# A change to a kernel

A Trainium2 kernel in Tile. Each change is traced through the code before it is run; then its result is given, and at the end why.

## The inputs

From the reference program:

~~~python
D_MODEL = 1024
BATCH = 1
SEQ = 256
DEPTH = 2
MEM_TOKENS = 256
N_BRANCH = 4
BRANCH_DIM = 512
CONV_DIM = 512
CONV_WIDTH = 3
DSA_HEADS = 8
DSA_HEAD_DIM = 64
IDX_HEADS = 8
IDX_DIM = 64
TOPK_MAX = 256
Q_BLOCK = 128
HG_HEADS = 4
HG_DK = 128
HG_DV = 128
HG_CHUNK = 64
MEM_HEADS = 4
MEM_HEAD_DIM = 128
ROPE_THETA = 500000.0
ROT_DIM = DSA_HEAD_DIM // 4
FFN_DIM = ((8 * D_MODEL // 3 + 255) // 256) * 256
EPS = 1e-6
SPLIT_SIZES = (CONV_DIM, CONV_DIM, CONV_DIM,
               DSA_HEADS * DSA_HEAD_DIM, DSA_HEAD_DIM, DSA_HEAD_DIM,
               IDX_HEADS * IDX_DIM, IDX_DIM, IDX_HEADS,
               HG_HEADS * HG_DK, HG_HEADS * HG_DK, HG_HEADS * HG_DV, HG_HEADS * HG_DV,
               MEM_HEADS * MEM_HEAD_DIM,
               N_BRANCH * D_MODEL)
IN_COLS = sum(SPLIT_SIZES)
GRID_W = 64
CTX_LEN = 256
CHUNK = GRID_W
N_EVEN = (DEPTH + 1) // 2
N_ODD = DEPTH // 2
GDN_HEADS = 4
GDN_DK = 128
GDN_DV = 128
GDN_QK = GDN_HEADS * GDN_DK
SHORT_CONV = 3
def setup_inputs(seed=0):
    out = dict(first_inputs(seed))
    for name, value in second_inputs(seed + 1).items():
        if name != "x":
            out[name + "_2"] = value
    return out
def setup_inputs(seed=0):
    import zlib
    import numpy as np
    out = dict(_drawn_inputs(seed))
    spreads = {}
    factors = {'dsa_q_norm': 8.0,
     'dsa_k_norm': 8.0,
     'hgrn_lower_bounds': 4.127,
     'hgrn_out_norm': 5.352,
     'mem_norm': 8.0,
     'mem_q_norm': 8.0,
     'mem_k_norm': 8.0,
     'ctx_2': 3.241,
     'c_ctx_2': 5.3,
     'mod_b_2': 3.051,
     'norm1_w_2': 8.0,
     'norm2_w_2': 8.0,
     'gdn_a_log_2': 3.087,
     'gdn_norm_w_2': 8.0,
     'gla_gate_w_2': 3.795,
     'gla_gate_b_2': 8.0,
     'gla_norm_w_2': 8.0,
     'hy_pos_w1_2': 4.086,
     'hy_pos_b1_2': 8.0,
     'hy_pos_w2_2': 3.466,
     'hy_pos_b2_2': 8.0,
     'hy_pos_w3_2': 3.66,
     'hy_pos_b3_2': 8.0,
     'hy_freq_2': 8.0,
     'hy_filt_out_2': 3.42,
     'final_norm_w_2': 2.803}
    for name, (base, spread) in spreads.items():
        noise = np.random.default_rng([zlib.crc32(name.encode()), seed]).standard_normal(out[name].shape)
        drawn = base * np.exp(spread * noise) if base else spread * noise
        out[name] = jnp.asarray(drawn.astype(out[name].dtype))
    for name, factor in factors.items():
        out[name] = (out[name] * factor).astype(out[name].dtype)
    return out
~~~

## The kernel

This version passes the check below. Parts that the changes do not touch are left out, as marked.

~~~python
import math
from contextlib import ExitStack, contextmanager
from itertools import chain
import numpy as np
import concourse.bass as bass
import concourse.tile as tile
from concourse import mybir
F32 = mybir.dt.float32
F32R = mybir.dt.float32r
I32 = mybir.dt.int32
U32 = mybir.dt.uint32
AF = mybir.ActivationFunctionType
OP = mybir.AluOpType
AX = mybir.AxisListType
D = 1024
S = 256
# ... lines 17 to 36 left out
def _constants():
# ... lines 38 to 40 left out
    lo = i % 64
    same = ch[:, None] == ch[None, :]
    parts = []
    def add(name, a):
        a = np.asarray(a, f).reshape(128, -1)
        o = sum(p.shape[1] for p in parts)
        CST_COLS[name] = (o, a.shape[1])
        parts.append(a)
    add("ident", np.eye(128))
    add("ones", np.ones((128, 128)))
    add("tri0", same & (i[:, None] <= i[None, :]))
# ... lines 52 to 57 stand in the diff
    neg = np.zeros((128, 256), f)
    neg[:, 128:] = np.where(i[None, :] <= i[:, None], 0.0, NEG)
    add("causal", neg)
    rot = np.zeros((128, 128), f)
    for r in range(2):
        for a in range(8):
            rot[64 * r + 8 + a, 64 * r + a] = -1.0
            rot[64 * r + a, 64 * r + 8 + a] = 1.0
    add("rot", rot)
    add("ind64", np.stack([ch == 0, ch == 1], 1))
    inv = (f(1.0) / (f(500000.0) ** (np.arange(0, 16, 2, dtype=f) / f(16)))).astype(f)
# ... lines 69 to 77 left out
def _constants2():
# ... lines 79 to 83 left out
    def add(name, a):
        a = np.asarray(a, f).reshape(128, -1)
        o = sum(p.shape[1] for p in parts)
        CST2_COLS[name] = (o, a.shape[1])
        parts.append(a)
# ... lines 89 to 94 left out
    for b in (16, 32):
        for d in range(2):
            half = (j // b) % 2
            cols = j[half == d]
            add(f"lm{b}_{d}", (cols[None, :] // (2 * b) == lo[:, None] // (2 * b)) & ((lo[:, None] // b) % 2 != d))
# ... lines 100 to 136 left out
for _name, _n in PARAMS:
    P_COLS[_name] = sum(max(abs(m), 1) for _, m in PARAMS[:len(P_COLS)])
NP = sum(max(abs(m), 1) for _, m in PARAMS)
# ... lines 140 to 152 left out
TILE_AT = {}
for _name, _tiles in TILES.items():
    _o = 0
    for _key, _pieces in _tiles:
        _n = sum(w for _, w in _pieces)
        TILE_AT[_name, _key] = (_o, _n)
        _o += ROWS.get(_name, D) * _n
def _unit(cols):
    return (KU, 256) if cols > 128 else (2 * KU, 128)
def layout(inputs):
    out = {}
    cols = []
    for name, n in PARAMS:
        v = inputs[name].reshape(-1)
        if n > 0:
            cols.append(v.reshape(n, 128))
        elif n < 0:
            cols.append(np.tile(v.reshape(-n, 64), (1, 2)))
        else:
            cols.append(np.concatenate([v, np.zeros(64, v.dtype)])[None])
    out["params"] = np.ascontiguousarray(np.concatenate(cols, 0).T)
    for name in ("x", "mem", "ctx_2"):
        out[name + "_T"] = np.ascontiguousarray(inputs[name][0].reshape(S, KT, 128).transpose(2, 1, 0)).reshape(128, KT * S)
    for name, tiles in TILES.items():
        w = inputs[name]
        w = w.reshape((-1,) + w.shape[-2:])
        parts = []
        for _, pieces in tiles:
            cut = [w[:, :, c:c + n] if c is not None else np.zeros(w.shape[:2] + (n,), w.dtype) for c, n in pieces]
            t = cut[0] if len(cut) == 1 else np.concatenate(cut, 2)
            step = 256 if name == "mod_w_2" else _unit(t.shape[2])[0] * 128
            for r in range(0, t.shape[1], step):
                u = t[:, r:r + step]
                u = u.reshape(u.shape[0], -1, 128, u.shape[2]).transpose(0, 2, 1, 3)
                parts.append(u.reshape(u.shape[0], -1))
# ... lines 188 to 191 left out
        self.tiles = tiles
# ... lines 193 to 196 left out
        self.h, self.l, self.n, self.pb, self.lp = h, l, n, pb, lp
class K:
# ... lines 199 to 201 left out
        self.bank, self.mmbank = "aux", "mm"
# ... lines 203 to 209 left out
        self.ps = es.enter_context(tc.tile_pool(name="ps", bufs=4, space=bass.MemoryType.PSUM))
# ... lines 211 to 225 left out
    def finish(self):
        for _ in self.bg or ():
# ... lines 228 to 233 left out
        return self.ps.tile([128, 512], F32, tag="mm", bufs=MMB, name="mm")
    def aux(self):
        return self.ps.tile([128, 512], F32, tag=self.bank, bufs=AXB[self.bank], name="aux")
    @contextmanager
    def banks(self, tag):
        was, self.bank = self.bank, tag
        yield
        self.bank = was
# ... lines 242 to 244 left out
        self.wpool, self.wb, self.mmbank, self.bank = lp, wb, bank, bank
        yield
        self.wpool, self.wb, self.mmbank, self.bank = was
    def c(self, name):
        o, n = CST_COLS[name]
        return self.cst[:, o:o + n]
    def setup(self):
        nc, A = self.nc, self.A
        self.cst = self.const.tile([128, CST.shape[1]], F32, name="cst")
        self.ident = self.c("ident")
        self.ones = self.c("ones")
# ... lines 256 to 264 left out
    def later(self, *dst):
        for t in dst:
# ... lines 267 to 279 left out
    def rstd(self, src, pt):
        nc = self.nc
        acc = None
        for k in range(KT):
# ... lines 284 to 289 left out
            if k >= NSQ - 1:
                for tb in range(2):
                    nc.tensor.matmul(pt[:, tb:tb + 1], sq[:, tb * 128:(tb + 1) * 128], self.ones[:, :1],
# ... lines 293 to 296 left out
    def rstd_bcast(self, src, r=None, bank="aux2"):
# ... lines 298 to 301 left out
        for tb in range(2):
            self.nc.tensor.matmul(pb[:, tb * 128:(tb + 1) * 128], r[:, tb:tb + 1].to_broadcast([128, 128]), self.ident,
                                  start=True, stop=True)
        return pb[:, :S]
    def ahead(self, src, g, lp, shift=None, parts=None):
# ... lines 307 to 309 left out
        if shift is not None:
            two = shift[:, :, None].to_broadcast([128, KT, 2])
            nc.vector.tensor_copy(uh[:, :, S:], two)
            nc.vector.tensor_tensor(ul[:, :, S:], two, uh[:, :, S:], OP.subtract)
# ... lines 314 to 317 left out
        return Ahead(uh, ul, n, lp.tile([128, S], F32, name="upb"), lp)
    def s_ahead(self, u, at, bank="mm", mws=((0, 128), (128, 128)), t=None):
# ... lines 320 to 336 left out
        for i, (p, (_, mw)) in enumerate(zip(ps, mws)):
# ... lines 338 to 341 left out
    def norm_ahead(self, u, src, bank="aux2"):
# ... lines 343 to 346 left out
    def norm_split(self, src, g, hh, hl, shift=None, r=None, bank="aux2", u=None):
# ... lines 348 to 360 left out
        self.nc.scalar.activation(hi, src, AF.Copy, scale=g)
        self.nc.vector.scalar_tensor_tensor(lo, src, g, hi, op0=OP.mult, op1=OP.subtract)
# ... lines 363 to 365 left out
    def weights(self, name, i, key, kt=KT):
        nc = self.nc
        units = {}
        o, cols = TILE_AT[name, key]
        src = self.A["t_" + name][i]
# ... lines 371 to 388 left out
        nc.tensor.matmul(ps, wh, xh, start=start, stop=False)
        nc.tensor.matmul(ps, wh, xl, start=False, stop=False)
        nc.tensor.matmul(ps, wl, xh, start=False, stop=stop)
    def s_tiles(self, ps, at, xh, xl, kt=KT, first=True, last=True, x0=0, mws=((0, 128), (128, 128)), k0=0):
# ... lines 393 to 462 left out
    def residual(self, k, ps, gcol=None):
# ... lines 464 to 469 left out
    def b1_setup(self):
# ... lines 471 to 496 left out
        for l in range(2):
            kv = self.b1_mem_kv(l, st, st, memh, meml, rm, None if l else ats)
# ... lines 499 to 540 left out
        for src, dst in ((lbv, lnlb), (oml, lnoml)):
# ... lines 542 to 565 left out
    def b1_mem_kv(self, l, lp, st, memh, meml, rm, at):
# ... lines 567 to 569 left out
        for i, ps in self.t_form("mem_w_kv", l, 0, 1024, memh, meml, at):
            dst = mk if i < 2 else mv
            for b in range(2):
                nc.scalar.activation(dst[:, b, (i % 2) * 256:(i % 2) * 256 + 256], ps[:, b * 256:(b + 1) * 256], AF.Copy,
                                     scale=rm[:, b:b + 1])
# ... lines 575 to 634 left out
    def br_b(self, l, hh, hl, lp, op):
# ... lines 636 to 640 left out
        for i, ps in self.s_form("w_in", l, O_DQ, 512, hh, hl):
# ... lines 642 to 648 left out
                    nc.tensor.matmul(pss[:, o:o + 2], sq[:, m, tb * 128:(tb + 1) * 128], self.c("ind64"), start=True,
                                     stop=True)
        at = self.weights("w_in", l, "k")
        ps = self.mm()
# ... lines 653 to 658 left out
            nc.tensor.matmul(pss[:, 16 + tb:17 + tb], sqk[:, tb * 128:(tb + 1) * 128], self.c("ind64")[:, 0:1],
                             start=True, stop=True)
# ... lines 661 to 671 left out
        at = self.weights("w_in", l, "v")
        ps = self.mm()
        self.s_tiles(ps, at, hh, hl, mws=((0, 72),))
# ... lines 675 to 684 left out
        for i, ps in self.s_form("w_in", l, O_IQ, 512, hh, hl):
# ... lines 686 to 691 left out
        for tb in range(2):
# ... lines 693 to 696 left out
            for jp in range(2):
                for u in range(2):
# ... lines 699 to 705 left out
                    nc.scalar.activation(rl[:, :, :ns], ps.rearrange("p (j s) -> p j s", j=2)[:, :, :ns], AF.Relu,
                                         scale=0.125)
# ... lines 708 to 723 left out
        for jp in range(2):
            py = self.aux()
            for u in range(2):
                r = slice(64 * u, 64 * u + 64)
                pT = lp.tile([128, 2, 2, S], F32, tag="bpT", bufs=2, name="bpT")
                for tb in range(2):
# ... lines 730 to 732 left out
                    pair = slice(hd[0], hd[1] + 1, 2)
# ... lines 734 to 739 left out
                    nc.vector.tensor_tensor(lv, ps.rearrange("p (j s) -> p j s", j=2)[:, :, :ns],
                                            bias[:, tb, None, :ns].to_broadcast(sh), OP.add)
# ... lines 742 to 744 left out
                    for jj, o in enumerate(hd):
                        nc.scalar.activation(lg[:, jj, :ns], lg[:, jj, :ns], AF.Exp, bias=nb[:, o:o + 1],
                                             scale=qs[:, o:o + 1], accum_out=sm[:, o:o + 1])
                    nc.vector.reciprocal(sm[:, pair], sm[:, pair])
                    nc.vector.tensor_tensor(lv, lv, sm[:, pair, None].to_broadcast(sh), OP.mult)
# ... lines 750 to 754 left out
                    nc.scalar.copy(pT[:, :, :tb + 1, tb * 128:(tb + 1) * 128],
# ... lines 756 to 762 left out
    def br_c(self, l, hh, hl, lp, op, first=None):
# ... lines 764 to 767 left out
    def br_c_pair(self, l, p, hh, hl, lp, bh, bl, first):
# ... lines 769 to 773 left out
        def silu2(dst, v):
            sg = lp.tile([128, 2, S], F32, tag="sg2", bufs=1, name="sg2")
            nc.scalar.activation(sg, v, AF.Tanh, scale=0.5)
            nc.vector.scalar_tensor_tensor(dst, sg, 1.0, v, op0=OP.add, op1=OP.mult)
        if first:
            z, hv = first
        else:
            z = lp.tile([128, 2, 256], F32, tag="cz", name="cz")
            hv = lp.tile([128, 2, 256], F32, name="chv")
            nc.scalar.copy(z, one(self.t_form("w_in", l, O_GF + c0, 256, hh, hl)))
            nc.scalar.copy(hv, one(self.t_form("w_in", l, O_GI + c0, 256, hh, hl)))
        hk = lp.tile([128, 2, 256], F32, name="chk")
        nc.scalar.activation(hk, z, AF.Sigmoid, scale=-1.0)
        lf = lp.tile([128, 2, 256], F32, name="clf")
        e = lp.tile([128, 2, 256], F32, name="ce")
        nc.vector.scalar_tensor_tensor(e, z, -1.0, z, op0=OP.mult, op1=OP.min)
        nc.scalar.activation(e, e, AF.Exp)
        nc.scalar.activation(e, e, AF.Ln, bias=1.0)
        nc.vector.scalar_tensor_tensor(lf, z, 0.0, e, op0=OP.min, op1=OP.subtract)
        if l == 1:
            lb = lp.tile([128, 3, 256], F32, name="clb")
            for i in range(3):
                nc.sync.dma_start(lb[:, i, :], self.lbd[i:i + 1, c0:c0 + 256].to_broadcast([128, 256]))
            def rows(i):
                return lb[:, None, i, :].to_broadcast([128, 2, 256])
            nc.vector.tensor_tensor(hk, hk, rows(0), OP.mult)
            nc.vector.tensor_tensor(lf, lf, rows(2), OP.add)
            nc.vector.tensor_tensor(z, lf, rows(1), OP.subtract)
            nc.vector.scalar_tensor_tensor(z, z, -1.0, z, op0=OP.mult, op1=OP.min)
            nc.scalar.activation(z, z, AF.Exp)
            nc.scalar.activation(z, z, AF.Ln, bias=1.0)
            nc.vector.tensor_tensor(lf, lf, rows(1), OP.max)
            nc.vector.tensor_tensor(lf, lf, z, OP.add)
# ... lines 807 to 810 left out
        e1 = lp.tile([128, 2, S], F32, name="ce1")
        e2 = lp.tile([128, 2, S], F32, name="ce2")
        e3 = lp.tile([128, 2, S], F32, name="ce3")
        ps = self.aux()
        for h in range(2):
            for tb in range(2):
                nc.tensor.matmul(ps[:, h * S + tb * 128:h * S + (tb + 1) * 128], lf[:, tb, h * 128:(h + 1) * 128],
# ... lines 818 to 821 left out
        nc.vector.tensor_tensor(e1.rearrange("p h (c t) -> p (h c) t", t=64), v, ref.to_broadcast([128, 8, 64]),
                                OP.subtract)
        nc.scalar.activation(e3, ps.rearrange(M2, m=2), AF.Exp)
        nc.scalar.activation(e2, e1, AF.Exp, scale=-1.0)
        nc.scalar.activation(e1, e1, AF.Exp)
        nc.vector.scalar_tensor_tensor(e1, e1, 0.5, hq, op0=OP.mult, op1=OP.mult)
        dl = lp.tile([128, 2, 4], F32, name="cdl")
        nc.vector.tensor_copy(dl, e3.rearrange("p h (c t) -> p h c t", t=64)[:, :, :, 63])
        nc.vector.scalar_tensor_tensor(e3, e3, 0.5, hq, op0=OP.mult, op1=OP.mult)
        ps = self.aux()
# ... lines 832 to 835 left out
        nc.vector.tensor_tensor(e2, e2, ps.rearrange(M2, m=2), OP.mult)
        ps = self.aux()
        for tb in range(2):
            nc.tensor.matmul(ps[:, tb * 256:(tb + 1) * 256], self.c("rev0"), lf[:, tb, :], start=True, stop=True)
        nc.scalar.activation(e, ps.rearrange(M2, m=2), AF.Exp)
        nc.vector.tensor_tensor(hk, hk, e, OP.mult)
        AT = lp.tile([128, 4, 64], F32, name="cAT")
        nc.vector.memset(AT, 0.0)
        ps = self.aux()
        for h in range(2):
            for c in range(4):
                u, tb = c % 2, c // 2
                o = (tb * 2 + h) * 64
                self.chunk_scores(ps, o, u, e2[:, h, c * 64:(c + 1) * 64], e1[:, h, c * 64:(c + 1) * 64], 0)
        self.masked(AT, ps[:, :256].rearrange("p (n t) -> p n t", t=64), 0)
        ST = lp.tile([128, 3, 2, 128], F32, name="cST")
        for c in range(3):
# ... lines 853 to 859 left out
            else:
                for h in range(2):
                    nc.vector.scalar_tensor_tensor(ST[:, c, h, :], ST[:, c - 1, h, :], dl[:, h, c:c + 1],
                                                   ps[:, h * 128:(h + 1) * 128], op0=OP.mult, op1=OP.add)
        on = lp.tile([128, 2, 256], F32, tag="cz", name="con")
        ss = lp.tile([128, 4], F32, name="css")
        for tb in range(2):
            po = self.aux()
            for h in range(2):
                for u in range(2):
                    c = 2 * tb + u
                    o = po[64 * u:64 * u + 64, h * 128:(h + 1) * 128]
                    nc.tensor.matmul(o, AT[64 * u:64 * u + 64, tb * 2 + h, :],
                                     hv[64 * u:64 * u + 64, tb, h * 128:(h + 1) * 128], start=True, stop=(c == 0))
                    if c:
                        nc.tensor.matmul(o, e3[:, h, c * 64:(c + 1) * 64], ST[:, c - 1, h, :], start=False, stop=True)
            nc.vector.tensor_copy(on[:, tb, :], po[:, :256])
# ... lines 877 to 882 left out
        ps = self.aux()
# ... lines 884 to 888 left out
        nc.vector.scalar_tensor_tensor(gg, ps.rearrange(M2, m=2), self.col("hgrn_out_norm", l), gg, op0=OP.mult,
                                       op1=OP.mult)
        self.tap(f"y_c{l}{p}", gg)
        self.split_scaled(gg, 0.5, bh[:, 2 * p:2 * p + 2, :], bl[:, 2 * p:2 * p + 2, :])
    def br_m(self, l, hh, hl, mkT, mv, lp, op):
# ... lines 894 to 896 left out
        for i, ps in self.s_form("w_in", l, O_MQ, 512, hh, hl):
# ... lines 898 to 900 left out
            nc.scalar.activation(q[:, 2 * i:2 * i + 2, :], v, AF.Copy, scale=self.col("mem_q_norm", l))
            for m in range(2):
                for tb in range(2):
                    o = tb * 4 + 2 * i + m
                    nc.tensor.matmul(pss[:, o:o + 1], sq[:, m, tb * 128:(tb + 1) * 128], self.ones[:, :1], start=True,
# ... lines 906 to 915 left out
        for h in range(4):
# ... lines 917 to 919 left out
            pair = slice(h, h + 5, 4)
# ... lines 921 to 928 left out
            for tb in range(2):
                o = tb * 4 + h
                nc.scalar.activation(p[:, tb, :], pv[:, tb, :], AF.Exp, bias=nb[:, o:o + 1], scale=qs[:, o:o + 1],
                                     accum_out=sm[:, o:o + 1])
            nc.vector.reciprocal(sm[:, pair], sm[:, pair])
            nc.vector.tensor_tensor(p, p, sm[:, pair, None].to_broadcast([128, 2, S]), OP.mult)
# ... lines 935 to 939 left out
            nc.scalar.copy(pT, pt.rearrange("p (b t) -> p b t", b=2))
# ... lines 941 to 946 left out
    def chunk_scores(self, ps, o, u, k, q, d):
        nc = self.nc
        full, part = (32, 0) if d == 0 else (0, 32)
        nc.tensor.matmul(ps[64 * u:64 * u + 64, o + full:o + full + 32], k, q[:, full:full + 32], start=True, stop=True)
        p = 64 * u + part
        nc.tensor.matmul(ps[p:p + 32, o + part:o + part + 32], k[:, part:part + 32], q[:, part:part + 32], start=True,
                         stop=True)
    def masked(self, dst, ps, d):
        nc = self.nc
        n = dst.shape[1]
        m = self.c(f"cm{d}").bitcast(U32)
        full, part = (32, 0) if d == 0 else (0, 32)
        nc.vector.copy_predicated(dst[:, :, full:full + 32], m[:, None, full:full + 32].to_broadcast([128, n, 32]),
                                  ps[:, :, full:full + 32])
        for u in range(2):
# ... lines 962 to 967 stand in the diff
        with self.pool(f"hp{l}") as hp:
            hh = hp.tile([128, KT, S], F32R, tag="hh", name="hh")
            hl = hp.tile([128, KT, S], F32R, tag="hl", name="hl")
            g = self.col("norm_mix", l * 8, 8)
            with self.pool(f"gp{l}") as gp:
                first = None
                if l:
                    first = [gp.tile([128, 2, 256], F32, tag="gate", bufs=2, name="gate") for _ in range(2)]
                    with self.pool("mu", "right") as up:
                        u = self.ahead(self.xT, g, up)
                        self.norm_ahead(u, self.xT)
                        for t, o in zip(first, (O_GF, O_GI)):
                            for _, ps in self.t_form("w_in", l, o, 256, u.h, u.l):
                                for tb in range(2):
                                    nc.scalar.activation(t[:, tb, :], ps[:, tb * 256:(tb + 1) * 256], AF.Copy,
                                                         scale=u.r[:, tb:tb + 1])
# ... lines 984 to 990 left out
                def lift(n, bh, bl, first=False, out=None):
                    gs = self.s_form("w_in", l, O_GATE + n * D, D, hh, hl)
                    ls = self.s_form("w_lift", l * 4 + n, 0, D, bh, bl, kt=4)
                    for (i, pg), (_, pl) in zip(gs, ls):
                        g = gp.tile([128, 512], F32, tag="gate", bufs=2, name="gate")
                        nc.scalar.activation(g, pg, AF.Tanh, scale=0.5)
# ... lines 997 to 1027 left out
            with self.pool("ff") as lp:
# ... lines 1029 to 1032 left out
                nc.scalar.copy(pb, self.rstd_bcast(self.xT))
# ... lines 1034 to 1039 left out
                self.ffn(hh, hl, l, "ffn_w_up", "ffn_w_up", FFN, "ffn_w_down", scale=pb)
# ... lines 1041 to 1043 left out
        two = "b2l0" in stages and "b1l1" in stages
# ... lines 1045 to 1057 left out
    def pick(self, r, n):
        return self.ident[:8, r:r + 1].to_broadcast([8, n])
    def mod_vec(self, i, vecs, blocks, lp):
        nc = self.nc
        w = self.A["t_mod_w_2"][i]
        for b in blocks:
            accs = [lp.tile([128, 512], F32, tag=f"macc{j}", bufs=1, name="macc") for j in range(len(vecs))]
            for k0 in range(0, KT, 2):
# ... lines 1066 to 1072 left out
                for k in range(2):
                    for acc, (cv, _) in zip(accs, vecs):
# ... lines 1075 to 1080 left out
            for acc, (_, out) in zip(accs, vecs):
                with self.banks("aux2"):
                    ps = self.aux()
                for m in range(4):
                    nc.tensor.matmul(ps[:, m:m + 1], acc[:, m * 128:(m + 1) * 128], self.ones[:, :1], start=True,
# ... lines 1086 to 1088 left out
    def gain(self, name, i, sc, dst):
        nc = self.nc
        nc.vector.scalar_tensor_tensor(dst, sc, 1.0, self.col(name, i * 8, 8), op0=OP.add, op1=OP.mult)
# ... lines 1092 to 1113 left out
    def conv3(self, ps, wcol, y):
        nc = self.nc
        nc.scalar.activation(y, ps, AF.Copy, scale=wcol(1))
        nc.vector.scalar_tensor_tensor(y[:, 1:], ps[:, :S - 1], wcol(0), y[:, 1:], op0=OP.mult, op1=OP.add)
        nc.vector.scalar_tensor_tensor(y[:, :S - 1], ps[:, 1:], wcol(2), y[:, :S - 1], op0=OP.mult, op1=OP.add)
    def conv3_pair(self, ps, wcol, y, lp):
        nc = self.nc
        t = [lp.tile([128, 2, S], F32, tag=f"c3{i}", name="c3") for i in range(2)]
        for m in range(2):
            for i, o in ((1, y), (0, t[0]), (2, t[1])):
                nc.scalar.activation(o[:, m, :], ps[:, m, :], AF.Copy, scale=wcol(i, m))
        nc.vector.tensor_tensor(y[:, :, 1:], y[:, :, 1:], t[0][:, :, :S - 1], OP.add)
        nc.vector.tensor_tensor(y[:, :, :S - 1], y[:, :, :S - 1], t[1][:, :, 1:], OP.add)
    def gla_proj(self, xh, xl, lat, lp, lt):
# ... lines 1128 to 1131 left out
        qT = None
        if lat:
            qT = lt.tile([128, 2, S], F32, name="lqT")
            nc.scalar.activation(qT, s_one(2064).rearrange(M2, m=2), AF.Copy, scale=0.125)
        kT = lt.tile([128, 2, S], F32, name="lkT")
        nc.scalar.copy(kT, s_one(2320).rearrange(M2, m=2))
        v = lp.tile([128, 2, 512], F32, tag="lv", name="lv")
        for i, ps in self.t_form("ab_w_in_2", 0, 2576, 512, xh, xl):
            nc.scalar.copy(v[:, :, i * 256:(i + 1) * 256], ps.rearrange("p (b n) -> p b n", b=2))
        return qT, kT, v
    def gla_gates(self, qT, kT, v, lat, smallT, lp, lt):
        nc, A = self.nc, self.A
        M2 = "p (m t) -> p m t"
        V2 = "p (c t) -> p c t"
        ktok = lt.tile([128, 2, 256], F32, name="lktok")
        ps = self.aux()
        for p in range(2):
            for b in range(2):
                nc.tensor.transpose(ps[:, b * 256 + p * 128:b * 256 + (p + 1) * 128], kT[:, p, b * 128:(b + 1) * 128],
                                    self.ident)
        nc.vector.tensor_copy(ktok, ps.rearrange(M2, m=2))
        gw = lt.tile([64, 256], F32, name="lgw")
        gwa, gba = A["gla_gate_w_2"], A["gla_gate_b_2"]
        for d in range(2):
# ... lines 1156 to 1161 stand in the diff
            gb = lt.tile([128, 256], F32, tag="lgb", name="lgb")
            nc.sync.dma_start(gb, bass.AP(tensor=gba.tensor, offset=gba.offset + d * 256, ap=[[0, 128], [1, 256]]))
            ps = self.aux()
            for b in range(2):
                nc.tensor.matmul(ps[:, b * 256:(b + 1) * 256], smallT[32 * d:32 * d + 16, b * 128:(b + 1) * 128],
                                 gw[32 * d:32 * d + 16, :], start=True, stop=True)
            nc.vector.tensor_tensor(la, ps.rearrange(M2, m=2),
                                    gb[:, None, :].to_broadcast([128, 2, 256]), OP.add)
            nc.vector.scalar_tensor_tensor(t, la, -1.0, la, op0=OP.mult, op1=OP.min)
# ... lines 1171 to 1224 stand in the diff
            kds.append(kd)
        return q3s, ATs, kds, dls
    def gla_scan(self, parts, v, lat, lp, states=None):
        nc = self.nc
        q3s, ATs, kds, dls = parts
        if lat:
            o = lp.tile([128, 2, 512], F32, name="lo")
            states = []
            for d in range(2):
                sd = lp.tile([128, 2, 2, 256], F32, name=f"lS{d}")
                nc.vector.memset(sd, 0.0)
                for r in range(2):
                    sv = self.std[64 * r:64 * r + 64, 2 + d, :].rearrange("p (a b) -> p a b", a=2)
# ... lines 1238 to 1272 stand in the diff
                        cols = slice(r * 128, (r + 1) * 128)
                        kv = ps[q, p * 256 + r * 128:p * 256 + (r + 1) * 128]
# ... lines 1275 to 1281 stand in the diff
        nc = self.nc
        n = len(first)
        tiles = ((i + n, ps) for i, ps in self.s_form("ab_w_in_2", 0, c0 + n * 256, 512 - n * 256, xh, xl))
        for i, ps in chain(enumerate(first), tiles):
            for m in range(2):
                k = 2 * i + m
                self.conv3(ps[:, m * S:(m + 1) * S], lambda j: self.col("ab_conv_w_2", j * 12 + w0 + k), y[:, k, :])
            v = y[:, 2 * i:2 * i + 2, :]
            sg = lp.tile([128, 2, S], F32, tag="dsg", bufs=1, name="dsg")
            nc.scalar.activation(sg, v, AF.Tanh)
            nc.vector.scalar_tensor_tensor(v, sg, 1.0, v, op0=OP.add, op1=OP.mult)
    def block_inverses(self, G, X, Y, lp):
        nc = self.nc
        sel = self.c2("odd")
        up = self.c2("upper")
        gv = G.rearrange("p d h b (i e t) -> p i t (d h b) e", i=2, e=2)
        B = lp.tile([128, 16, 16, 2], F32, tag="ivb", bufs=2, name="ivb")
        nc.scalar.activation(B, gv[:, 0], AF.Copy, scale=up[:, 0:1])
        for e in range(2):
            nc.vector.scalar_tensor_tensor(B[:, :, :, e], gv[:, 1, :, :, e], up[:, 1:2], B[:, :, :, e], op0=OP.mult,
                                           op1=OP.add)
        C = lp.tile([128, 16, 2, 16], F32, tag="ivc", bufs=2, name="ivc")
        def turn(dst, src):
            nc.vector.transpose(dst.rearrange("p a b c -> p (a b c)"), src.rearrange("p a b c -> p (a b c)"))
# ... lines 1306 to 1313 left out
        for j in range(1, 15):
            nc.vector.tensor_tensor(t, W[:, j:j + 1, :].to_broadcast(sh), W[:, :, j:j + 1].to_broadcast(sh), OP.mult)
            nc.vector.tensor_tensor(W, W, t, OP.add)
        nc.vector.tensor_tensor(W, W, eye, OP.add)
        for dst, src in ((X, W.rearrange("p a b -> p b a")), (Y, W)):
            C = lp.tile([128, 16, 2, 16], F32, tag="ivc", bufs=2, name="ivc")
            nc.scalar.activation(C[:, :, 0, :], src, AF.Copy, scale=sel[:, 0:1])
# ... lines 1321 to 1323 left out
            dv = dst.rearrange("p d n (i e t) -> p i t (d n) e", i=2, e=2)
            nc.scalar.activation(dv[:, 0], B, AF.Copy, scale=up[:, 0:1])
            nc.vector.tensor_scalar(dv[:, 1], B, up[:, 1:2], None, op0=OP.mult)
    def gdn(self, xh, xl, lat, gab, lp, states, side=None, vp=None, first=()):
# ... lines 1328 to 1336 left out
        kT = b0.tile([128, 4, S], F32, name="dkT")
        ss = lp.tile([128, 2, 4], F32, name="dss")
        ik = lp.tile([128, 2, 4], F32, name="dik")
        def keys():
            self.conv_tiles(512, 4, kT, xh, xl, b2, first)
            for b in range(2):
                ps = self.aux()
                for h in range(4):
                    nc.tensor.transpose(ps[:, h * 128:(h + 1) * 128], kT[:, h, b * 128:(b + 1) * 128], self.ident)
# ... lines 1346 to 1356 left out
        def values():
            vT = (vp or b2).tile([128, 4, S], F32, tag="lv", name="dvT")
            self.conv_tiles(1024, 8, vT, xh, xl, b2)
            for b in range(2):
# ... lines 1361 to 1363 left out
                nc.vector.tensor_tensor(vtok[:, b, :].rearrange(H4, h=4), ps.rearrange(H4, h=4),
                                        ik[:, b, :, None].to_broadcast([128, 4, 128]), OP.mult)
        if not lat:
# ... lines 1367 to 1377 left out
        nc.scalar.activation(al[:, 0, :], al[:, 0, :], AF.Exp)
# ... lines 1379 to 1382 left out
        nc.vector.tensor_tensor(g, gab[:, :, 0:8], al[:, None, 1, :].to_broadcast(bc8), OP.add)
        nc.vector.scalar_tensor_tensor(gt, g, -1.0, g, op0=OP.mult, op1=OP.min)
        nc.scalar.activation(gt, gt, AF.Exp)
        nc.scalar.activation(gt, gt, AF.Ln, bias=1.0)
        nc.vector.scalar_tensor_tensor(g, g, 0.0, gt, op0=OP.max, op1=OP.add)
        nc.vector.scalar_tensor_tensor(g, g, -1.0, al[:, None, 0, :].to_broadcast(bc8), op0=OP.mult, op1=OP.mult)
        nc.scalar.activation(beta, gab[:, :, 8:16], AF.Tanh, scale=0.5)
# ... lines 1390 to 1393 left out
        if lat:
# ... lines 1395 to 1398 left out
        rows = b2.tile([8, 2, 2, S], F32, name="drows")
        pt = self.aux()
        for d in range(2):
            ps = self.aux()
            for b in range(2):
                nc.tensor.matmul(ps[:8, b * 128:(b + 1) * 128], g[:, b, :], self.c(f"tri{d}"), start=True, stop=True)
            nc.vector.tensor_copy(rows[:, d, 0, :], ps[:8, :S])
            rv = rows[:, d, 0, :].rearrange("p (c t) -> p c t", t=64)
            li = 63 if d == 0 else 0
            nc.vector.tensor_tensor(rows[:, d, 1, :].rearrange("p (c t) -> p c t", t=64),
                                    rv[:, :, li:li + 1].to_broadcast([8, 4, 64]), rv, OP.subtract)
            for a in range(2):
                for b in range(2):
                    o = ((a * 2 + b) * 2 + d) * 8
                    nc.tensor.transpose(pt[:, o:o + 8], rows[:, d, a, b * 128:(b + 1) * 128], self.ident[:8, :8])
# ... lines 1414 to 1418 left out
        nc.scalar.activation(ge.rearrange("p a b d h -> p (a b d h)"), gc.rearrange("p a b d h -> p (a b d h)"), AF.Exp)
# ... lines 1420 to 1424 left out
        ps = self.aux()
        for d in range(2):
            li = 63 if d == 0 else 0
            rl = rows[:, d, 0, :].rearrange("p (c t) -> p c t", t=64)[:, :, li]
# ... lines 1429 to 1432 left out
        nc.scalar.activation(glb.rearrange("p d h c -> p (d h c)"), ps[:, :32], AF.Exp)
        G = b1.tile([128, 2, 4, 2, 64], F32, name="dG")
        for d in range(2):
            rv = rows[:, d, 0, :].rearrange("p (b u t) -> p b u t", b=2, u=2)
            for hp in range(2):
# ... lines 1438 to 1444 left out
                for hh in range(2):
                    h = 2 * hp + hh
                    for b in range(2):
                        o = hh * 128 + b * 64
                        nc.vector.scalar_tensor_tensor(G[:, d, h, b, :], ps[:, o:o + 64], gc[:, 0, b, d, h:h + 1],
                                                       self.c2(f"neg{d}"), op0=OP.subtract, op1=OP.min)
        Gf = G.rearrange("p d h b t -> p (d h b t)")
        nc.scalar.activation(Gf, Gf, AF.Exp)
        for d in range(2):
            for b in range(2):
                nc.vector.tensor_tensor(G[:, d, :, b, :], G[:, d, :, b, :],
                                        wn[:, b, d, :, None].to_broadcast([128, 4, 64]), OP.mult)
        if lat:
            qT = lp.tile([128, 4, S], F32, name="dqT")
            self.conv_tiles(0, 0, qT, xh, xl, b2)
            pq = self.aux()
            for h in range(4):
                sq = b2.tile([128, S], F32, tag="dsq", bufs=2, name="dsq")
                nc.scalar.square(sq, qT[:, h, :])
                for b in range(2):
                    nc.tensor.matmul(pq[:, b * 4 + h:b * 4 + h + 1], sq[:, b * 128:(b + 1) * 128], self.ones[:, :1],
# ... lines 1466 to 1472 left out
            for h in range(4):
                for c in range(4):
                    u, b = c % 2, c // 2
                    o = (h * 2 + b) * 64
                    nc.tensor.matmul(ps[64 * u:64 * u + 64, o:o + 64], kT[:, h, c * 64:(c + 1) * 64],
                                     qT[:, h, c * 64:(c + 1) * 64], start=True, stop=True)
# ... lines 1479 to 1481 left out
        ps = self.aux()
        for h in range(4):
            for c in range(4):
                u, b = c % 2, c // 2
                o = (h * 2 + b) * 64
                nc.tensor.matmul(ps[64 * u:64 * u + 64, o:o + 64], kT[:, h, c * 64:(c + 1) * 64],
                                 kT[:, h, c * 64:(c + 1) * 64], start=True, stop=True)
# ... lines 1489 to 1491 left out
        if lat:
            values()
        es2.close()
        with self.pool("inv", side) as ip:
# ... lines 1496 to 1501 left out
            for bs in (16, 32):
                for d in range(2):
# ... lines 1504 to 1508 left out
                    def mask(h):
                        return self.c2(f"lm{bs}_{h}").bitcast(U32).rearrange("p (m b) -> p m b", b=bs)[:, None, :, :] \
                            .to_broadcast(sh)
                    p1 = self.aux()
                    for n in range(8):
                        for u in range(2):
                            r = slice(64 * u, 64 * u + 64)
                            nc.tensor.matmul(p1[r, n * 32:(n + 1) * 32], gv[r, n, :], xv[r, n], start=True, stop=True)
                    nc.scalar.copy(tv, blocks(p1, 0))
                    p2 = self.aux()
                    for n in range(8):
                        for u in range(2):
                            r = slice(64 * u, 64 * u + 64)
                            nc.tensor.matmul(p2[r, n * 32:(n + 1) * 32], T[r, d, n, :], yv[r, n], start=True, stop=True)
                    nc.vector.copy_predicated(yv, mask(1 - d), blocks(p2, 0))
# ... lines 1524 to 1530 left out
        for d in range(2):
            for b in range(2):
                nc.vector.tensor_tensor(kd[:, d, b, :].rearrange(H4, h=4), ktok[:, b, :].rearrange(H4, h=4),
                                        kw[:, b, d, :, None].to_broadcast([128, 4, 128]), OP.mult)
        nge = b3.tile([128, 2, 2, 4], F32, name="dnge")
        nc.vector.tensor_scalar(nge, ge[:, 0], -1.0, None, op0=OP.mult)
        if lat:
            o = lp.tile([128, 2, 512], F32, tag="dktok", name="do")
            states = []
# ... lines 1540 to 1543 left out
        seen = set()
        for n in range(4):
            for d in range(2):
# ... lines 1547 to 1549 left out
                src, dst = (states[d][:, n % 2], states[d][:, 1 - n % 2]) if lat else (states[d], states[d])
# ... lines 1551 to 1596 left out
        for b in range(2):
            po = self.aux()
# ... lines 1599 to 1610 left out
        at = self.weights("ab_w_in_2", 0, "s")
# ... lines 1612 to 1642 left out
        for i, ps in self.s_form("ab_w_in_2", 0, goff, 512, xh, xl):
# ... lines 1644 to 1697 left out
    def b2_layer0(self, beside):
        nc, tc, A = self.nc, self.tc, self.A
        with self.pool("l0") as hp, self.pool("fl", "right") as fp:
# ... lines 1701 to 1703 left out
            with ExitStack() as el, ExitStack() as eg:
# ... lines 1705 to 1715 left out
                lt = eg.enter_context(self.pool("l0b1", "right"))
# ... lines 1717 to 1761 left out
    def rsplit(self, shape, src, lp, tag, bufs=1):
# ... lines 1763 to 1791 left out
    def fill(self, n, bank="mm"):
# ... lines 1793 to 1795 left out
    def filters(self, lp):
# ... lines 1797 to 1806 left out
        for n in range(2):
            for q in range(4):
# ... lines 1809 to 1839 left out
                dst = self.spec[:, n * 2 + q // 2, :].rearrange("p (i f n) -> p i f n", i=2, f=2)
# ... lines 1841 to 1843 left out
    def long_conv(self, n, q, z, lp, gate=None):
# ... lines 1845 to 1958 left out
        two = "b2l0" in stages or "b2l1" in stages
        self.setup()
        es = ExitStack()
        self.two, self.p2 = two, None
# ... lines 1963 to 2016 left out
~~~

## The check

Each version is built for the chip and then run in the instruction-level simulator with its race detector on. The run must end, and the outputs must be finite and agree with the reference within bounds. A version can fail by a data race, a semaphore race, a deadlock, NaN or inf, wrong values, a read of memory that it has not written, or a refusal by the build. The simulator fills memory that was never written with NaN and refuses most reads of bytes that still belong to an earlier tile. Tile gives a tile its slot at its first write; tiles of one tag take their slots in the order in which the code first writes them, while other ready work may be reordered; a deadlock over slots is found when the kernel is built.

## Change 1, to the kernel above

~~~diff
--- before.py
+++ after.py
@@ -52,6 +52,10 @@
     add("tri1", same & (i[:, None] >= i[None, :]))
     add("rev0", same & (i[:, None] > i[None, :]))
     add("rev1", same & (i[:, None] < i[None, :]))
+    add("up0", i[:, None] <= i[None, :])
+    add("up1", i[:, None] >= i[None, :])
+    add("rest0", i[:, None] > i[None, :])
+    add("rest1", i[:, None] < i[None, :])
     j = np.arange(64)
     add("cm0", lo[:, None] <= j[None, :])
     add("cm1", lo[:, None] >= j[None, :])
@@ -962,6 +966,13 @@
             r = slice(64 * u + part, 64 * u + part + 32)
             nc.vector.copy_predicated(dst[r, :, part:part + 32], m[r, None, part:part + 32].to_broadcast([32, n, 32]),
                                       ps[r, :, part:part + 32])
+    def pairs(self, dst, ps, px, d):
+        nc = self.nc
+        n = dst.shape[1]
+        nc.vector.copy_predicated(dst, self.c(f"tri{d}").bitcast(U32)[:, None, :].to_broadcast([128, n, 128]),
+                                  ps[:, :n * 128].rearrange("p (n t) -> p n t", n=n))
+        r = slice(64 * d, 64 * d + 64)
+        nc.scalar.copy(dst[r, :, 64 * (1 - d):64 * (2 - d)], px[r, :n * 64].rearrange("p (n t) -> p n t", n=n))
     def b1_layer(self, l, beside=None):
         nc, A, tc = self.nc, self.A, self.tc
         self.rate = RATES[1]
@@ -1156,6 +1167,9 @@
             nc.sync.dma_start(gw[32 * d:32 * d + 16, :], gwa[0, d])
         R = 1.0 / 16
         q3s, ATs, kds, dls = [], [], [], []
+        if lat:
+            e2w = lt.tile([128, 2, 2, S], F32, name="le2w")
+            nc.vector.memset(e2w, 0.0)
         for d in range(2):
             la = lt.tile([128, 2, 256], F32, tag="lla", name="lla")
             t = lt.tile([128, 2, 256], F32, tag="le1", name="llt")
@@ -1171,54 +1185,81 @@
             nc.scalar.activation(t, t, AF.Exp)
             nc.scalar.activation(t, t, AF.Ln, bias=1.0)
             nc.vector.scalar_tensor_tensor(la, la, 0.0, t, op0=OP.min, op1=OP.subtract)
-            dl = lp.tile([128, 2, 4], F32, name=f"ldl{d}")
+            dl = lp.tile([128, 2, 2], F32, name=f"ldl{d}")
             dls.append(dl)
             if lat:
                 ps = self.aux()
                 for p in range(2):
                     for b in range(2):
                         nc.tensor.matmul(ps[:, p * S + b * 128:p * S + (b + 1) * 128],
-                                         la[:, b, p * 128:(p + 1) * 128], self.c(f"tri{d}"), start=True, stop=True)
+                                         la[:, b, p * 128:(p + 1) * 128], self.c(f"up{d}"), start=True, stop=True)
                 cv = ps.rearrange(V2, t=64)
+                cb = ps.rearrange(V2, t=128)
                 ri = 32 if d == 0 else 31
                 ref = lt.tile([128, 8, 1], F32, tag="lref", name="lref")
                 nc.vector.tensor_copy(ref, cv[:, :, ri:ri + 1])
+                mid = lt.tile([128, 4, 1], F32, tag="lmid", name="lmid")
+                nc.vector.tensor_copy(mid, cb[:, :, 63 + d:64 + d])
                 e1 = lt.tile([128, 2, S], F32, tag="le1", name="le1")
-                e2 = lt.tile([128, 2, S], F32, tag="le2", name="le2")
                 e3 = lp.tile([128, 2, S], F32, name=f"le3{d}")
+                f = lt.tile([128, 4, 128], F32, tag="lf", name="lf")
                 nc.vector.tensor_tensor(e1.rearrange("p a (c t) -> p (a c) t", t=64), cv,
                                         ref.to_broadcast([128, 8, 64]), OP.subtract)
+                nc.vector.tensor_tensor(f, cb, mid.to_broadcast([128, 4, 128]), OP.subtract)
                 nc.scalar.activation(e3, ps.rearrange(M2, m=2), AF.Exp, scale=R)
-                nc.scalar.activation(e2, e1, AF.Exp, scale=-R)
+                c64 = "p a (c h t) -> p h (a c) t"
+                for w in range(2):
+                    nc.scalar.activation(e2w[:, w].rearrange(c64, h=2, t=32)[:, w],
+                                         e1.rearrange(c64, h=2, t=32)[:, w], AF.Exp, scale=-R)
                 nc.scalar.activation(e1, e1, AF.Exp, scale=R)
+                fs, fq = slice(64 * d, 64 * d + 64), slice(64 * (1 - d), 64 * (2 - d))
+                nc.scalar.activation(f[:, :, fs], f[:, :, fs], AF.Exp, scale=-R)
+                nc.scalar.activation(f[:, :, fq], f[:, :, fq], AF.Exp, scale=R)
                 nc.vector.tensor_tensor(e1, e1, qT, OP.mult)
-                nc.vector.tensor_tensor(e2, e2, kT, OP.mult)
-                li = 63 if d == 0 else 0
-                nc.vector.tensor_copy(dl, e3.rearrange("p a (c t) -> p a c t", t=64)[:, :, :, li])
+                for w in range(2):
+                    v2 = e2w[:, w].rearrange(c64, h=2, t=32)[:, w]
+                    nc.vector.tensor_tensor(v2, v2, kT.rearrange(c64, h=2, t=32)[:, w], OP.mult)
+                for t, z in ((fs, kT), (fq, qT)):
+                    nc.vector.tensor_tensor(f[:, :, t], f[:, :, t],
+                                            z.rearrange("p a (b t) -> p (a b) t", t=128)[:, :, t], OP.mult)
+                li = 127 if d == 0 else 0
+                nc.vector.tensor_copy(dl, e3.rearrange("p a (b t) -> p a b t", t=128)[:, :, :, li])
                 nc.vector.tensor_tensor(e3, e3, qT, OP.mult)
                 q3s.append(e3)
-                AT = lp.tile([128, 8, 64], F32, name=f"lAT{d}")
+                AT = lp.tile([128, 8, 128], F32, name=f"lAT{d}")
                 nc.vector.memset(AT, 0.0)
+                pa = [self.aux() for _ in range(2)]
+                for p in range(2):
+                    for b in range(2):
+                        for r in range(2):
+                            g, w = p * 2 + b, slice(64 * r, 64 * r + 64)
+                            t = slice(b * 128, (b + 1) * 128)
+                            o = pa[r][:, g * 128:(g + 1) * 128]
+                            nc.tensor.matmul(o, e2w[w, d, p, t], e1[w, p, t], start=True, stop=False)
+                            h = slice(32 * (1 - d), 32 * (2 - d))
+                            nc.tensor.matmul(o.rearrange("p (c t) -> p c t", t=64)[:, :, h], e2w[w, 1 - d, p, t],
+                                             e1[w, p, t].rearrange("p (c t) -> p c t", t=64)[:, :, h], start=False,
+                                             stop=True)
+                px = [self.aux() for _ in range(2)]
+                for p in range(2):
+                    for b in range(2):
+                        for r in range(2):
+                            g, w = p * 2 + b, slice(64 * r, 64 * r + 64)
+                            nc.tensor.matmul(px[r][:, g * 64:(g + 1) * 64], f[w, g, :], f[w, g, fq], start=True,
+                                             stop=True)
                 for r in range(2):
-                    pa = self.aux()
-                    for p in range(2):
-                        for c in range(4):
-                            u, b = c % 2, c // 2
-                            o = (p * 2 + b) * 64
-                            self.chunk_scores(pa, o, u, e2[64 * r:64 * r + 64, p, c * 64:(c + 1) * 64],
-                                              e1[64 * r:64 * r + 64, p, c * 64:(c + 1) * 64], d)
-                    self.masked(AT[:, r * 4:r * 4 + 4, :], pa[:, :256].rearrange(V2, t=64), d)
+                    self.pairs(AT[:, r * 4:r * 4 + 4, :], pa[r], px[r], d)
                 ATs.append(AT)
             else:
                 ps = self.aux()
                 for p in range(2):
                     for b in range(2):
-                        nc.tensor.matmul(ps[:, p * 4 + b * 2:p * 4 + b * 2 + 2], la[:, b, p * 128:(p + 1) * 128],
-                                         self.c("ind64"), start=True, stop=True)
-                nc.scalar.activation(dl.rearrange("p a c -> p (a c)"), ps[:, :8], AF.Exp, scale=R)
+                        nc.tensor.matmul(ps[:, p * 2 + b:p * 2 + b + 1], la[:, b, p * 128:(p + 1) * 128],
+                                         self.ones[:, :1], start=True, stop=True)
+                nc.scalar.activation(dl.rearrange("p a b -> p (a b)"), ps[:, :4], AF.Exp, scale=R)
             ps = self.aux()
             for b in range(2):
-                nc.tensor.matmul(ps[:, b * 256:(b + 1) * 256], self.c(f"rev{d}"), la[:, b, :], start=True, stop=True)
+                nc.tensor.matmul(ps[:, b * 256:(b + 1) * 256], self.c(f"rest{d}"), la[:, b, :], start=True, stop=True)
             kd = lp.tile([128, 2, 256], F32, name=f"lkd{d}")
             nc.scalar.activation(kd, ps.rearrange(M2, m=2), AF.Exp, scale=R)
             nc.vector.tensor_tensor(kd, kd, ktok, OP.mult)
@@ -1238,35 +1279,31 @@
                     nc.sync.dma_start(sd[64 * r:64 * r + 64, 0, :, r * 128:(r + 1) * 128],
                                       sv[:, :, r * 128:(r + 1) * 128])
                 states.append(sd)
-        seen = set()
-        for n in range(4):
+        for n in range(2):
             for d in range(2):
-                c = n if d == 0 else 3 - n
-                u, b = c % 2, c // 2
-                rows = slice(64 * u, 64 * u + 64)
+                b = n if d == 0 else 1 - n
                 if lat:
-                    src, dst = states[d][:, n % 2], states[d][:, 1 - n % 2]
+                    src, dst = states[d][:, n], states[d][:, 1 - n]
                     po = self.aux()
                     for p in range(2):
-                        reg = po[rows, p * 256:(p + 1) * 256]
-                        nc.tensor.matmul(reg, q3s[d][:, p, c * 64:(c + 1) * 64], src[:, p, :], start=True, stop=False)
+                        reg = po[:, p * 256:(p + 1) * 256]
+                        nc.tensor.matmul(reg, q3s[d][:, p, b * 128:(b + 1) * 128], src[:, p, :], start=True, stop=False)
                         for r in range(2):
-                            nc.tensor.matmul(reg[:, r * 128:(r + 1) * 128], ATs[d][rows, r * 4 + p * 2 + b, :],
-                                             v[rows, b, (2 * p + r) * 128:(2 * p + r + 1) * 128], start=False,
+                            nc.tensor.matmul(reg[:, r * 128:(r + 1) * 128], ATs[d][:, r * 4 + p * 2 + b, :],
+                                             v[:, b, (2 * p + r) * 128:(2 * p + r + 1) * 128], start=False,
                                              stop=(r == 1))
-                    if c in seen:
-                        nc.vector.tensor_tensor(o[rows, b, :], o[rows, b, :], po[rows, :], OP.add)
+                    if n == 0:
+                        nc.vector.tensor_copy(o[:, b, :], po)
                     else:
-                        nc.vector.tensor_copy(o[rows, b, :], po[rows, :])
-                    seen.add(c)
-                    if n == 3:
+                        nc.vector.tensor_tensor(o[:, b, :], o[:, b, :], po, OP.add)
+                    if n == 1:
                         continue
                 else:
                     src = dst = states[d]
                 ps = self.aux()
                 for p in range(2):
-                    nc.tensor.matmul(ps[:, p * 256:(p + 1) * 256], kds[d][rows, b, p * 128:(p + 1) * 128],
-                                     v[rows, b, p * 256:(p + 1) * 256], start=True, stop=True)
+                    nc.tensor.matmul(ps[:, p * 256:(p + 1) * 256], kds[d][:, b, p * 128:(p + 1) * 128],
+                                     v[:, b, p * 256:(p + 1) * 256], start=True, stop=True)
                 for r in range(2):
                     for p in range(2):
                         q = slice(64 * r, 64 * r + 64)
@@ -1275,7 +1312,7 @@
                         if not lat and n == 0:
                             nc.vector.tensor_copy(dst[q, p, cols], kv)
                         else:
-                            nc.vector.scalar_tensor_tensor(dst[q, p, cols], src[q, p, cols], dls[d][q, p, c:c + 1], kv,
+                            nc.vector.scalar_tensor_tensor(dst[q, p, cols], src[q, p, cols], dls[d][q, p, b:b + 1], kv,
                                                            op0=OP.mult, op1=OP.add)
         return o if lat else None
     def conv_tiles(self, c0, w0, y, xh, xl, lp, first=()):
~~~

### Trace

1. The diff, hunk by hunk.
- Constants: `up0`, `up1`, `rest0`, `rest1`, 128 columns each, triangles without the `same` chunk mask; `cst` grows by 2 KiB per partition.
- `pairs`: new; a `copy_predicated` from PSUM under `tri{d}`, and a ScalarE copy of a 64-partition block of `px`.
- `e2w` [128,2,2,256] in `lt`, 4 KiB, zeroed once before the `d` loop.
- `gla_gates` body: `dl` becomes [128,2,2]; prefix sums by `up{d}`; new `mid` and `f` (2 KiB); `e2` removed; `AT` becomes [128,8,128]; two `pa` and two `px` tiles from `self.aux()`; the loops bind the names `t`, `g`, `w`, `h`, `o`; context path sums with `ones`; `kd` uses `rest{d}`.
- `gla_scan`: two steps of 128 tokens, `seen` removed, all 128 partitions used.
- State update: `dls[d][q, p, b:b + 1]`.

2. Does rebinding `t` harm the gate code? `for t, z in ((fs, kT), (fq, qT))` and `t = slice(b * 128, ...)` overwrite it after its last use, `la, la, 0.0, t`. The next trip of `d` begins with `t = lt.tile(..., tag="le1", name="llt")`. Closed.

3. Writers of `e2w`. With `c64 = "p a (c h t) -> p h (a c) t"`, h=2, t=32, c=4; `(a c)` merges since a steps 256 = 4×64. `e2w[:, w]` receives only half `w` of each 64-chunk; the other half keeps the memset's zero for both `d`. The activations read `e1` before the in-place `AF.Exp` on `e1`, in code order, with Tile tracking the tile. The d=1 writes follow d=0's matmul reads as a tracked write-after-read.

4. Can an exponent overflow where the old split avoided it? The first matmul multiplies `e2w[w, d, p, t]` with all 128 queries. For d=0, `ri` = 32: keys 0..31 give exp(−R(cum_k − ref)) ≤ 1, since cum falls with position. Queries 32..63 give exp(R(cum_q − ref)) ≤ 1; queries 0..31 give a large factor, times a small key factor. The second matmul takes keys 32..63 (large factor) against `h` = 32:64 only (small factor). Large never meets large, including across the two chunks of a block. For d=1, `ri` = 31: first matmul keys 32..63 (small), second keys 0..31 (large) against `h` = 0:32 (small). The zero halves multiply `e1`, giving NaN only if `e1` is inf; an inf in `e1` would already have entered the diagonal product `k[:, part:part + 32]`, `q[:, part:part + 32]` of `chunk_scores`, and the differences to `ref` are the same numbers, since the block prefix cancels within a chunk. In `f`, d=0: `mid` = position 63; keys `fs` = 0:64 have cum ≥ mid and scale −R, queries `fq` = 64:128 have cum ≤ mid and scale R: all ≤ 1. d=1: `mid` = position 64, `fs` = 64:128, `fq` = 0:64, again all ≤ 1. No new inf arises; `e3` over 128 tokens can only underflow.

5. PSUM accumulation in `pa[r]`. Groups g = 0..3 occupy columns 0:128, 128:256, 256:384, 384:512 of one bank. The Trainium skill, "PSUM — Partial Sum Buffer", states that a first matmul clears the written-bits of the bank, not the data, and that matmuls complete in program order. For each g the `start=True` matmul sets the bits on its 128 columns and the `start=False` matmul follows at once, adding onto columns g·128+32:64 and +96:128 (d=0). The next `start=True` in that bank comes after the group is complete. The strided output [128,2,32] and moving operand [64,2,32] match in count, and both keep partitions in dim 0. Rows r=0 (partitions 0:64) and r=1 (64:128) write different tiles, so different row tiles never share a bank.

6. `pairs`. `tri0` keeps k ≤ q in the same chunk: keys 32..63 against queries 0..31 hold 0 from the zero half and are masked anyway. All 512 columns × 128 partitions of `pa[r]` are written (lhsT [64,128]). `px[r]` is written in columns 0:256 and read as `px[r, :n * 64]` with n=4. For d=0 the copy takes partitions 0:64 (keys of chunk 0) into columns 64:128; for d=1 partitions 64:128 into columns 0:64. Source and destination start on the same partition. The fourth block of `AT` keeps `memset(AT, 0.0)`. `f[w, g, :]` uses g = p·2+b, matching `cb` and `"p (a b) t"`. VectorE reads `pa`, ScalarE reads `px`: separate tiles, one PSUM input each.

7. Slots of the `aux` tag. Code order: writes to pa[0], pa[1], then px[0], px[1], then `pairs(…, pa[0], px[0])` and `pairs(…, pa[1], px[1])`. Does a small `bufs` deadlock? pa[0] is released by the `copy_predicated` of r=0 alone, which depends on pa[0], `tri` and the memset, not on `px`. With 2 slots: the prefix `ps` is freed by its readers (`ref`, `mid`, `e1`, `f`, `e3`), none of which needs `pa`. pa[0] and pa[1] take the slots. px[0] takes pa[0]'s slot after that copy. The `copy_predicated` of r=1 writes `AT[:, 4:8]`, disjoint from the ScalarE copy into `AT[0:64, 0:4, 64:128]`; even if ordered behind it by tile, that copy needs only px[0]. px[1] then takes pa[1]'s slot, while later px[0] matmuls interleave with px[1]: px[0] is complete only after g=3, which follows px[1]'s first write in code order. If both the ordering by tile held and TensorE kept that order, px[1] would wait on a copy waiting on px[0]'s last matmul; px[0]'s later matmuls are not first writes, so they may be moved ahead. With 1 slot, pa[0] and pa[1] are still separable the same way. The value of `AXB` and the active bank are in lines left out. No cycle follows from the printed lines.

8. `gla_scan`. n=0: d=0 has b=0, d=1 has b=1, both `tensor_copy` into `o[:, b, :]`. n=1: d=0 has b=1, d=1 has b=0, both add. Each block is copied once, then added once. `src` = slot 0 at n=0 (memset plus DMA), `dst` = slot 1, read at n=1; off-diagonal parts of slot 1 keep `memset(sd, 0.0)`. In `po`, p=0 starts on columns 0:256 and finishes both adds before p=1 starts on 256:512. All 512 columns are written before the read.

9. Decay factors. `dl` is copied from `e3` at `li` = 127 or 0, the whole-block sum, before `e3` is multiplied by `qT`. The context path writes `ps[:, 0:4]` at p·2+b and reads `ps[:, :4]` as `(a b)`. `rest0` sums tokens after each position in the block, agreeing with a state that advances by 128. The context step n=0 copies, n=1 scales by `dls[d][q, p, b:b + 1]`, b ≤ 1.

10. Space. `cst` +2 KiB, two `AT` tiles +2 KiB each, `e2w` + `f` − `le2` = +4 KiB, about 10 KiB in this phase. The other pool sizes are left out, so no total can be formed.

11. Weighing. The algebra matches the 64-chunk scan, every new read has a writer, and no new overflow appears. The open risks are space and the slot count of `aux`, neither shown to fail. The riskiest new access is the `start=False` strided matmul into `pa[r]`, closed by the directly preceding `nc.tensor.matmul(o, e2w[w, d, p, t], e1[w, p, t], start=True, stop=False)`. The forecast is a pass.

Verdict before the run: it passes the check (chance of passing: 62 in 100).

### Result

The version passed the check.

## Why change 1 passed

A near version failed with a data race:

~~~text
PsumBankConflict: PSUM bank conflict (core 0): PE WRITE(aux_16831) and the earlier PE WRITE(aux_16831) both use PSUM bank 7, partitions 0-31, and nothing orders them: the earlier instruction is PE instruction #10565 and engine PE is only synchronized with PE instructions through #10546. PSUM collision: two Tensor Engine matmuls from different row tiles (stationary operands at SBUF partitions 0 and 64, tiling mode 64x128) write the same PSUM bank quadrant (partitions 0-127 and 0-127) without ordering. The PE array runs different row tiles of one tiling mode concurrently; on trn2 this is NRT error 1004 (PSUM_COLLISION) at 4 or more fp32 columns per matmul and silently wrong sums at 1-2 columns [cut]
~~~

From that version to this one:

~~~diff
--- before.py
+++ after.py
@@ -1241,13 +1241,13 @@
                                              e1[w, p, t].rearrange("p (c t) -> p c t", t=64)[:, :, h], start=False,
                                              stop=True)
-                px = self.aux()
+                px = [self.aux() for _ in range(2)]
                 for p in range(2):
                     for b in range(2):
                         for r in range(2):
                             g, w = p * 2 + b, slice(64 * r, 64 * r + 64)
-                            nc.tensor.matmul(px[:, (r * 4 + g) * 64:(r * 4 + g + 1) * 64], f[w, g, :], f[w, g, fq],
-                                             start=True, stop=True)
+                            nc.tensor.matmul(px[r][:, g * 64:(g + 1) * 64], f[w, g, :], f[w, g, fq], start=True,
+                                             stop=True)
                 for r in range(2):
-                    self.pairs(AT[:, r * 4:r * 4 + 4, :], pa[r], px[:, r * 256:(r + 1) * 256], d)
+                    self.pairs(AT[:, r * 4:r * 4 + 4, :], pa[r], px[r], d)
                 ATs.append(AT)
             else:
~~~

The change replaces the 64-chunk score products with 128-token blocks, and its most fragile place is the pair of matmul loops over `r`. With `w = slice(64 * r, 64 * r + 64)`, the stationary operand `f[w, g, :]` starts at SBUF partition 0 for r=0 and 64 for r=1. These are two row tiles, and each writes all 128 output partitions.

The near version had `px = self.aux()` and wrote `px[:, (r * 4 + g) * 64:(r * 4 + g + 1) * 64]`. Both row tiles thus filled one bank, at columns 0:256 and 256:512, with `r` innermost. The message names two PE writes of `aux_16831` in bank 7, stationary operands at partitions 0 and 64, unordered; these are those `px` matmuls, since only the `px` lines differ between the two versions and the second one passed. The rule comes from the message, and the Trainium skill, "PSUM — Partial Sum Buffer", agrees: different row tiles may not write one bank at once, and trn2 raises error 1004 at 4 or more fp32 columns. Each matmul here writes 64.

The line `px = [self.aux() for _ in range(2)]` gives each row tile its own bank, as `pa = [self.aux() for _ in range(2)]` does for the in-chunk scores. The chip was not run.

The trace in hindsight. Step 5 states the deciding rule for matmuls of one tiling mode whose outputs share PSUM partitions with nothing ordering them, "different row tiles never share a bank", though for `pa`. Step 6 notes the per-`r` tiles `px[r]` without applying that rule to them. Step 11 names the strided `start=False` matmul as the riskiest access, while the near version shows the risk lay in `px`. Step 7 rested on `AXB` and the active bank, which are left out, and on matmuls being moved ahead, which the check allows but does not promise; step 10 could form no total. The pass settles both: the build found no slot cycle and the space sufficed. Step 4's overflow argument is confirmed for these inputs only.

To carry over. When a change adds matmuls of one tiling mode whose stationary operands start at different SBUF partitions, such as 0 and 64, and whose outputs share PSUM partitions with nothing ordering them, check for every such loop that each row tile writes its own PSUM tile; disjoint columns of one bank do not separate them.
